# A change to a kernel

A Trainium2 kernel in raw Bass. Each change is traced through the code before it is run; then its result is given, and at the end why.

## The inputs

From the reference program:

~~~python
D_MODEL = 1024
BATCH = 1
SEQ = 1024
DEPTH = 1
N_MLA_HEADS = 4
MLA_NOPE_DIM = 64
MLA_ROPE_DIM = 32
MLA_QK_DIM = MLA_NOPE_DIM + MLA_ROPE_DIM
MLA_V_DIM = 64
MLA_Q_RANK = 384
MLA_KV_RANK = 256
MLA_WIDTH = N_MLA_HEADS * MLA_V_DIM
N_FOX_HEADS = 4
FOX_HEAD_DIM = 64
FOX_WIDTH = N_FOX_HEADS * FOX_HEAD_DIM
FOX_FORGET_BIAS_INIT = 3.0
S5_GROUPS = 16
S5_GROUP_CH = 16
S5_STATE = 64
S5_WIDTH = S5_GROUPS * S5_GROUP_CH
N_BRANCHES = 3
BRANCH_WIDTH = 256
D_FF = 2816
CONV_WIDTH = 3
Q_BLOCK = 128
ROPE_THETA = 10000.0
NORM_EPS = 1e-6
NEG_INF = -1e30
IN_WIDTHS = (MLA_Q_RANK, MLA_KV_RANK, MLA_ROPE_DIM,
             FOX_WIDTH, FOX_WIDTH, FOX_WIDTH, N_FOX_HEADS,
             S5_WIDTH, N_BRANCHES * D_MODEL)
D_IN = sum(IN_WIDTHS)
kernel_name = "hybrid_mla_fox_s5_gated_trunk"
~~~

The reference program's inputs, by name, type and shape:

~~~text
x: float32 [1, 1024, 1024]
positions: int32 [1, 1024]
attn_norm_g: float32 [1, 1024]
w_in: float32 [1, 1024, 4772]
q_lat_norm_g: float32 [1, 384]
w_uq: float32 [1, 384, 4, 96]
kv_lat_norm_g: float32 [1, 256]
w_ukv: float32 [1, 256, 4, 128]
mla_q_norm_g: float32 [1, 96]
mla_k_norm_g: float32 [1, 96]
fox_q_norm_g: float32 [1, 64]
fox_k_norm_g: float32 [1, 64]
fox_f_bias: float32 [1, 4]
s5_lambda_re: float32 [1, 16, 64]
s5_lambda_im: float32 [1, 16, 64]
s5_b_re: float32 [1, 16, 64, 16]
s5_b_im: float32 [1, 16, 64, 16]
s5_c_re: float32 [1, 16, 16, 64]
s5_c_im: float32 [1, 16, 16, 64]
s5_d: float32 [1, 16, 16]
s5_log_step: float32 [1, 16]
s5_w_glu: float32 [1, 256, 256]
s5_b_glu: float32 [1, 256]
w_branch: float32 [1, 3, 256, 1024]
w_out: float32 [1, 1024, 1024]
ffn_norm_g: float32 [1, 1024]
w_up: float32 [1, 1024, 5632]
ffn_conv_w: float32 [1, 3, 5632]
w_down: float32 [1, 2816, 1024]
~~~

## The kernel

This version passes the check below. Parts that the changes do not touch are left out, as marked.

~~~python
from contextlib import ExitStack
import math
import numpy as np
import concourse.bass as bass
from concourse import mybir
F32 = mybir.dt.float32
F32R = mybir.dt.float32r
BF16 = mybir.dt.bfloat16
I32 = mybir.dt.int32
ALU = mybir.AluOpType
ACT = mybir.ActivationFunctionType
AX = mybir.AxisListType
P = 128
T, D, KD = 1024, 1024, 8
TT = T // P
BANK = 512
Q_RANK, KV_RANK = 384, 256
H, NOPE, ROPE = 4, 64, 32
QK = NOPE + ROPE
VD = 64
FH, FD = 4, 64
GR, GC, ST = 16, 16, 64
CH = 8
NCH = T // CH
# ... lines 25 to 28 left out
C_FQ = C_KR + ROPE
C_FK, C_FV = C_FQ + 256, C_FQ + 512
# ... lines 31 to 38 stand in the diff
    def on(self, eng, base=None):
        self.eng, self.base = eng, base
        return self
    def __call__(self, ins):
        ins.then_inc(self.sem, 1)
# ... lines 44 to 48 left out
class Programs:
    def __init__(self, scalar, vector, tensor, gpsimd=None, sync=None, done=None):
        self.scalar, self.vector, self.tensor = scalar, vector, tensor
        self.gpsimd, self.sync, self.done = gpsimd, sync, done
def cols(tensor, off, *dims):
    n = math.prod(dims)
    ap = tensor[:, off:off + n]
    if len(dims) == 1:
        return ap
    names = "abcd"[:len(dims)]
    return ap.rearrange(f"p ({' '.join(names)}) -> p {' '.join(names)}",
                        **{k: v for k, v in zip(names[1:], dims[1:])})
def setup(nc, ctx, ins):
    m = Memory()
    m.nc, m.ctx, m.ins = nc, ctx, ins
    m.sb = lambda name, shape, dt=F32: ctx.enter_context(nc.sbuf_tensor(name, shape, dt))
    m.scope, m.held = ctx.enter_context(ExitStack()), []
    def sem(name):
        m.held.append(m.scope.enter_context(nc.semaphore(name)))
        return m.held[-1]
    m.sem = sem
    m.R = m.sb("split_arena", [P, RW], F32R)
    m.F = m.sb("plain_arena", [P, FW], F32)
    m.ident = m.sb("ident", [P, P])
# ... lines 73 to 80 left out
    m.stat = m.sb("stat", [P, 64])
    m.statb = m.sb("statb", [P, 64])
    m.cidx = m.sb("cidx", [P, P])
    m.ps = ctx.enter_context(nc.psum_tensor("ps", [P, 8, BANK], F32))
# ... lines 85 to 88 left out
    m.scr_gate = nc.dram_tensor("scr_gate", (3 * KD, P, T), F32, kind="Internal").ap()
# ... lines 90 to 99 left out
def f32(ap):
    return ap.bitcast(F32)
class NormAndTurn:
    def __init__(self, m, tag, gain, squares_to, scaled_to):
        self.m, self.gain, self.squares_to, self.scaled_to = m, gain, squares_to, scaled_to
        self.rows = cols(m.F, 0, TT, D)
        self.sq_done, self.ms_done, self.rstd_done, self.scaled, self.turned, self.hi_done, self.done = (
            m.sem(f"{tag}_{n}") for n in ("sq", "ms", "rstd", "scaled", "turned", "hi", "lo"))
        self.ssq, self.rstd, self.expo = m.stat[:, 0:TT], m.stat[:, 8:8 + TT], m.stat[:, 16:16 + TT]
# ... lines 109 to 148 left out
def stage_load_norm_project(m):
# ... lines 150 to 154 left out
    NW = 288
    m.lat = cols(m.F, 0, TT, 672)
    m.fqk = cols(m.F, 5376, TT, 512)
    m.fvf = cols(m.F, 5376 + 4096, TT, 260)
    m.u = cols(m.F, 11552, GR, CH, GC)
    raw = [cols(m.F, 13600 + i * 4 * NW, 4, NW) for i in range(2)]
    W0 = 2 * KD * T
    w_hi = [cols(m.R, W0 + i * 2 * KD * NW, KD, NW) for i in range(2)]
    w_lo = [cols(m.R, W0 + (2 * i + 1) * KD * NW, KD, NW) for i in range(2)]
# ... lines 164 to 167 left out
    def dest(c, t):
        first, n = chunks[c]
# ... lines 170 to 176 left out
    def made(n):
        width = chunks[n // TT][1]
# ... lines 179 to 184 stand in the diff
            for i in range(TT):
                sp.dma_start(nrm.rows[:, i, :], m.ins["x"][0, i * P:(i + 1) * P, :]).then_inc(x_in[i], 16)
            cw = m.ins["ffn_conv_w"][0]
            sp.dma_start(m.vecs[0:44, :].rearrange("f (j c) -> f j c", j=CONV),
                         cw.rearrange("j (f c) -> f j c", c=P)).then_inc(vec_in, 16)
            at = 44
# ... lines 191 to 194 left out
            at = 0
            for v in (m.ins["mla_q_norm_g"], m.ins["mla_k_norm_g"], m.ins["fox_q_norm_g"], m.ins["fox_k_norm_g"], m.ins["fox_f_bias"]):
                n = v.shape[1]
                sp.dma_start(m.rowg[:, at:at + n], v[0].partition_broadcast(P)).then_inc(row_in, 16)
                at += n
            for c, (first, n) in enumerate(chunks):
                for half in range(2):
# ... lines 202 to 207 stand in the diff
            sp.wait_ge(out_act, nch * TT // 2)
            sp.wait_ge(out_dve, nch * TT // 2)
# ... lines 210 to 212 left out
        def _(pool):
# ... lines 214 to 217 left out
            m.pool_step(nc.gpsimd.tensor_copy(m.identb[:], m.ident[:]))
            m.pool_step(nc.gpsimd.memset(m.maskb[:], 0.0))
            nc.gpsimd.affine_select(out=m.maskb[:], in_=m.maskb[:], compare_op=ALU.is_ge, fill=NEG,
# ... lines 221 to 226 stand in the diff
            pe.wait_ge(vec_in, 96)
            for j in range(CONV):
                nc.tensor.transpose(m.ps[:, 5, j * P:j * P + 44], m.vecs[0:44, j * P:(j + 1) * P], m.ident[0:44, 0:44])
            nc.tensor.transpose(m.ps[:, 5, 3 * P:3 * P + 67], m.vecs[0:67, 0:P], m.ident[0:67, 0:67]).then_inc(vec_turned, 1)
# ... lines 231 to 234 left out
            for c, (first, width) in enumerate(chunks):
                pe.wait_ge(w_lo_done, 2 * c + 2)
                for t in range(TT):
                    bank = n % 4
# ... lines 239 to 253 left out
        def _(act):
# ... lines 255 to 260 left out
            def split(c, half):
# ... lines 262 to 265 left out
                nc.scalar.activation(w_hi[c % 2][:, 4 * half:4 * half + 4, 0:n], raw[half][:, :, 0:n], ACT.Copy).then_inc(w_hi_done, 1)
            for c in range(2):
                split(c, 0), split(c, 1)
            for n in range(nch * TT):
                if n % 2 == 0:
                    act.wait_ge(prod, n + 1)
# ... lines 272 to 277 stand in the diff
            nc.vector.tensor_copy(m.conv_w, m.ps[:, 5, 0:3 * P].rearrange("p (j c) -> p j c", j=CONV)[:, :, 0:44]).then_inc(vec_done, 1)
            nc.vector.tensor_copy(m.colv[:, 132:155], m.ps[:, 5, 3 * P + 44:3 * P + 67]).then_inc(vec_done, 1)
# ... lines 280 to 287 left out
            def split(c, half):
                n = chunks[c][1]
                dve.wait_ge(w_hi_done, 2 * c + half + 1)
                hi = w_hi[c % 2][:, 4 * half:4 * half + 4, 0:n]
# ... lines 292 to 295 left out
            for n in range(nch * TT):
# ... lines 297 to 299 left out
                if n % TT == TT - 1 and n // TT + 2 < nch:
                    split(n // TT + 2, 0), split(n // TT + 2, 1)
# ... lines 302 to 336 stand in the diff
            half, j = divmod(i, self.PER_HALF)
            u, h = divmod(half, 2)
# ... lines 339 to 375 stand in the diff
    def copy_out(self, act):
# ... lines 377 to 394 stand in the diff
    nmax, rsum, rinv = m.stat[:, 0:2], m.stat[:, 2:4], m.stat[:, 4:6]
    S = [m.ps[:, 0:2, :].rearrange("p b n -> p (b n)"), m.ps[:, 2:4, :].rearrange("p b n -> p (b n)")]
    fills, after_turn = [], {}
    order = []
# ... lines 399 to 401 left out
    for s in range(ATT_STEPS + 2):
        if s < ATT_STEPS:
            order.append(("s", s))
# ... lines 405 to 411 stand in the diff
            order.append(("qk", s // TT + 1))
    qk_until, t_until = {}, {}
    for what, n in order:
# ... lines 415 to 424 left out
        for what, n in order:
# ... lines 426 to 472 left out
        h, half = divmod(g, 2)
# ... lines 474 to 476 left out
    def scalar(act):
        f = 0
        for what, n in order:
            if what == "f":
                fill.scalar(act, n)
                continue
            if what == "s":
                keys = (n % TT + 1) * P
                fill.copy_made(act)
                act.wait_ge(negmax, n + 1)
                if n >= 2:
                    act.wait_ge(filled, t_until[n - 2])
                    act.wait_ge(rs, n - 1)
                nc.scalar.activation(p_buf[n % 2][:, 0:keys], S[n % 2][:, 0:keys], ACT.Exp, bias=nmax[:, n % 2:n % 2 + 1],
                                     accum_out=rsum[:, n % 2:n % 2 + 1]).then_inc(exped, 1)
                continue
            if what in ("qk", "t"):
                while f < len(fills) and fills[f][0] == ("qk" if what == "qk" else "p") and fills[f][1] == n:
                    act.wait_ge(filled, f + 1)
                    if what == "qk":
                        _, h, w, half = fills[f]
                        if half == 0 and w == 0 and h >= 2:
                            act.wait_ge(scores, (h - 1) * TT)
                        dst = (q_t, k_t)[w][h % 2][0:kd, half * BANK:(half + 1) * BANK]
                        nc.scalar.activation(dst, ps[0:kd, 4 + f % 2, :], ACT.Copy).then_inc(copied, 1)
                    else:
                        _, s, a, c = fills[f]
                        if a == 0 and s >= 2:
                            act.wait_ge(pv, s - 1)
                        nc.scalar.activation(pt_buf[s % 2][:, a * P:(a + c) * P], ps[:, 4 + f % 2, 0:c * P], ACT.Copy).then_inc(copied, 1)
                    f += 1
            if what == "v" and n % 4 == 3:
                g = n // 4
                rows, k, cut = out_rows(g)
                act.wait_ge(pv, n + 1)
# ... lines 512 to 520 stand in the diff
                    dve.wait_ge(exped, n - 1)
                nc.vector.tensor_reduce(nmax[:, n % 2:n % 2 + 1], S[n % 2][:, 0:keys], AX.X, ALU.max, negate=True).then_inc(negmax, 1)
                dve.wait_ge(exped, n + 1)
                nc.vector.reciprocal(rinv[:, n % 2:n % 2 + 1], rsum[:, n % 2:n % 2 + 1]).then_inc(rs, 1)
                dve.wait_ge(rs, n + 1)
                nc.vector.tensor_scalar(p_buf[n % 2][:, 0:keys], p_buf[n % 2][:, 0:keys], rinv[:, n % 2:n % 2 + 1], None,
                                        ALU.mult).then_inc(normed, 1)
            elif what == "v" and n % 4 == 3:
                g = n // 4
                rows, k, cut = out_rows(g)
                dve.wait_ge(o_hi, g + 1)
# ... lines 532 to 540 stand in the diff
    qk = m.fqk.rearrange("p t (g d) -> p (t g) d", d=FD)
    KA = FD + 2
# ... lines 543 to 545 left out
    small = [cols(m.F, 15712 + 32 * i, TT, FH) for i in range(12)]
    z, e, den, s1, s2, acc, tot, pre, cum, ez, one_c, _ = small
    ones = cols(m.F, 16096, P)
    upper = cols(m.F, 16224, P)
    q_t = [cols(m.F, 5376 + i * T, T) for i in range(2)]
    k_t = [cols(m.F, 5376 + (2 + i) * T, T) for i in range(2)]
    p_buf = [cols(m.F, 11552 + i * T, T) for i in range(2)]
    pt_buf = [cols(m.F, 11552 + (2 + i) * T, T) for i in range(2)]
    W0 = 2 * KD * T
    m.br_hi = cols(m.R, W0, 6, T)
    m.br_lo = cols(m.R, W0 + 6 * T, 6, T)
    sq_done, ms_done, rstd_done, const, z_done, e_done, log_done, sum_done, prep = (
        m.sem(f"fox_{n}") for n in ("sq", "ms", "rstd", "const", "z", "e", "log", "sum", "prep"))
# ... lines 559 to 572 stand in the diff
            nc.gpsimd.memset(expo, -0.5).then_inc(const, 1)
            nc.gpsimd.memset(ones, 1.0).then_inc(const, 1)
# ... lines 575 to 591 stand in the diff
            pe.wait_ge(const, 3)
# ... lines 593 to 599 stand in the diff
            step = m.dve_step.on(dve)
            V = nc.vector
# ... lines 602 to 608 stand in the diff
            step(V.tensor_tensor(s1, e, den, ALU.mult))
            step(V.tensor_tensor(s2, s1, s1, ALU.mult))
            step(V.tensor_scalar(acc, s2, 2.0 / 17, 2.0 / 15, ALU.mult, ALU.add))
            for k in (13, 11, 9, 7, 5, 3, 1):
                step(V.tensor_tensor(acc, acc, s2, ALU.mult))
# ... lines 614 to 620 stand in the diff
            dve.wait_ge(sum_done, 1)
# ... lines 622 to 626 left out
            step(V.memset(aug[:, :, 0:FH, FD:FD + 1], 1.0))
# ... lines 628 to 634 stand in the diff
            step(V.tensor_tensor(aug[:, :, 0:FH, 0:FD], sqv[:, :, 0:FH, :],
                                 gq.unsqueeze(1).unsqueeze(1).to_broadcast([P, TT, FH, FD]), ALU.mult))
            V.tensor_tensor(aug[:, :, FH:2 * FH, 0:FD], sqv[:, :, FH:2 * FH, :],
                            gk.unsqueeze(1).unsqueeze(1).to_broadcast([P, TT, FH, FD]), ALU.mult).then_inc(prep, 1)
# ... lines 639 to 647 left out
    V = nc.vector
# ... lines 649 to 651 left out
        step(V.scalar_tensor_tensor(out=ang, in0=turns, scalar=-part, in1=ang, op0=ALU.mult, op1=ALU.add))
    step(V.tensor_scalar(ang, ang, PI32, -PI32, ALU.min, ALU.max))
    step(V.scalar_tensor_tensor(out=absang, in0=ang, scalar=-1.0, in1=ang, op0=ALU.mult, op1=ALU.min))
    return V.tensor_scalar(absang, absang, math.pi / 2, None, ALU.add)
def stage_mla(m):
    nc = m.nc
    lat = cols(m.F, 0, TT, 672)
    lat_t = cols(m.F, 7168, 5, T)
    w_uq = cols(m.F, 15360, 3, H * QK)
    w_ukv = cols(m.F, 16512, 2, H * 2 * NOPE)
    q = cols(m.F, 12288, TT, H, QK)
    kv = cols(m.F, 0, TT, H, 2 * NOPE)
    k = cols(m.F, 7168, TT, H, QK)
    v = cols(m.F, 10240, TT, H, VD)
    lsq = cols(m.F, 12288, TT, Q_RANK)
    sq = cols(m.F, 0, TT * H, QK)
    ang, sin, cos, turns, t1 = (cols(m.F, 5376 + i * 128, TT, ROPE // 2) for i in range(5))
    pos_i, pos8, kr = cols(m.F, 6016, P), cols(m.F, 6144, P), cols(m.F, 6272, TT, ROPE)
    pos_f, inv_freq = cols(m.F, 6528, TT), cols(m.F, 6536, ROPE // 2)
    tmp = [cols(m.F, 15360 + i * 512, TT, H, ROPE // 2) for i in range(2)]
    q_t = [cols(m.F, i * T, T) for i in range(2)]
    k_t = [cols(m.F, (2 + i) * T, T) for i in range(2)]
    p_buf = [cols(m.F, 4096, T), cols(m.F, 15360, T)]
    pt_buf = [cols(m.F, 5120 + i * T, T) for i in range(2)]
    ssq, rstd, expo = m.stat[:, 0:48], m.statb[:, 0:48], cols(m.F, 6560, 48)
    gq, gk = m.rowg[:, 0:QK], m.rowg[:, QK:2 * QK]
    lat_in, w_in, pos_in, const, pos_t, sq_done, ms_done, rstd_done, ang_done, rope_done, scaled, filled, copied, q_prod, kv_prod, q_out, kv_out, prep = (
        m.sem(f"mla_{n}") for n in ("lat_in", "w_in", "pos_in", "const", "pos_t", "sq", "ms", "rstd", "ang", "sincos", "scaled",
                                    "filled", "copied", "q_prod", "kv_prod", "q_out", "kv_out", "prep"))
# ... lines 681 to 714 stand in the diff
            for f in range(10):
                act.wait_ge(filled, f + 1)
                r, half = divmod(f, 2)
                g = m.g_qlat[:, r:r + 1] if r < 3 else m.g_kvlat[:, r - 3:r - 2]
                nc.scalar.activation(lat_t[:, r, half * BANK:(half + 1) * BANK], m.ps[:, f % 4, :], ACT.Copy, scale=g).then_inc(copied, 1)
# ... lines 720 to 732 stand in the diff
                for half in range(2):
                    if f >= 4:
                        pe.wait_ge(copied, f - 3)
                    for j in range(4):
                        tr = nc.tensor.transpose(m.ps[:, f % 4, j * P:(j + 1) * P], lat[:, 4 * half + j, r * P:(r + 1) * P], m.ident[:])
                    tr.then_inc(filled, 1)
                    f += 1
            pe.wait_ge(copied, 10)
            pe.wait_ge(w_in, 32)
            for t in range(TT):
                if t >= 4:
                    pe.wait_ge(q_out, t - 3)
                for r in range(3):
                    mm = nc.tensor.matmul(m.ps[:, t % 4, 0:H * QK], lat_t[:, r, t * P:(t + 1) * P], w_uq[:, r, :], start=(r == 0), stop=(r == 2))
                mm.then_inc(q_prod, 1)
                if t >= 2:
                    pe.wait_ge(kv_out, t - 1)
# ... lines 750 to 756 stand in the diff
            step = m.dve_step.on(dve)
            V = nc.vector
            dve.wait_ge(pos_in, 16)
            V.tensor_copy(pos8[0:TT, :], pos_i.bitcast(I32)[0:TT, :]).then_inc(pos_t, 1)
            step(V.tensor_scalar(gq, gq, float(QK) ** -0.5, None, ALU.mult))
            dve.wait_ge(lat_in, 16)
            for n, (a, b) in enumerate(((0, Q_RANK), (Q_RANK, Q_RANK + KV_RANK))):
                part = lsq[:, :, 0:b - a]
                step(V.tensor_tensor(part, lat[:, :, a:b], lat[:, :, a:b], ALU.mult))
                step(V.tensor_reduce(ssq[:, 8 * n:8 * n + 8], part, AX.X, ALU.add))
# ... lines 767 to 773 stand in the diff
            reduced(nc, step, ang, t1, turns).then_inc(ang_done, 1)
# ... lines 775 to 779 left out
            for t in range(TT):
                dve.wait_ge(kv_prod, t + 1)
                V.tensor_copy(kv[:, t].rearrange("p h d -> p (h d)"), m.ps[:, 4 + t % 2, :]).then_inc(kv_out, 1)
            dve.wait_ge(kv_out, TT)
# ... lines 784 to 796 stand in the diff
                step(V.tensor_tensor(sq, flat, rstd[:, 16:48].unsqueeze(2).to_broadcast([P, TT * H, QK]), ALU.mult))
                step(V.tensor_tensor(flat, sq, g.unsqueeze(1).to_broadcast([P, TT * H, QK]), ALU.mult))
# ... lines 799 to 808 left out
def stage_s5(m):
    nc = m.nc
    J = GR // 2
    u = cols(m.F, 0, GR, CH, GC)
    u_t = cols(m.F, 2048, GR, NCH)
# ... lines 814 to 824 left out
    tmp, rho = cols(m.F, 0, J, NCH), cols(m.F, 1024, J, NCH)
    y = cols(m.F, 12800, CH, GR, GC)
# ... lines 827 to 842 stand in the diff
    cc = [cols(m.F, 15488 + i * 128, J, GC) for i in range(2)]
    d_row = cols(m.F, 15744, GR, GC)
# ... lines 845 to 849 left out
    s = {n: m.sem(f"s5_{n}") for n in names}
    ps = m.ps
# ... lines 852 to 857 stand in the diff
            for i, v in enumerate((m.ins["s5_lambda_re"], m.ins["s5_lambda_im"])):
                sp.dma_start(rows[0:J, i * P:(i + 1) * P], v[0].rearrange("(j g) p -> j (g p)", g=2)).then_inc(s["r_in"], 16)
            sp.dma_start(stp[0:J, 0:2], m.ins["s5_log_step"][0].rearrange("(j g) -> j g", g=2)).then_inc(s["r_in"], 16)
            for i, v in enumerate((m.ins["s5_c_re"], m.ins["s5_c_im"])):
                vj = v[0].rearrange("(j g) h p -> g j h p", g=2)
                for g in range(2):
                    for j in range(J):
                        sp.dma_start(crow[i][j * GC:(j + 1) * GC, g * ST:(g + 1) * ST], vj[g, j]).then_inc(s["c_in"], 16)
            for i, v in enumerate((m.ins["s5_b_re"], m.ins["s5_b_im"])):
                vj = v[0].rearrange("(j g) p h -> g p j h", g=2)
                for g in range(2):
# ... lines 869 to 880 stand in the diff
        def _(pool):
            nc.gpsimd.iota(ki.bitcast(I32), pattern=[[1, 9]], base=0, channel_multiplier=0).then_inc(s["cst"], 1)
# ... lines 883 to 891 stand in the diff
            A(e9, a9, ACT.Exp).then_inc(s["sc9"], 1)
            A(l_im, p9, ACT.Sin).then_inc(s["sc9"], 1)
# ... lines 894 to 906 stand in the diff
                A(dst, ps[:, 4 + f, :].rearrange("p (g s h) -> p g s h", g=4, s=CH), ACT.Gelu_apprx_tanh).then_inc(s["y_cp"], 1)
            for f in range(4):
# ... lines 909 to 912 left out
                A(sg[f % 2], ps[:, 4 + f, :], ACT.Sigmoid, bias=m.b_glu[:, mt:mt + 1]).then_inc(s["g_sg"], 1)
                act.wait_ge(s["g_y"], f + 1)
                A(m.br_hi[:, 4 + mt, half * BANK:(half + 1) * BANK], y_out(f), ACT.Copy).then_inc(s["g_hi"], 1)
# ... lines 916 to 921 stand in the diff
                tr = nc.tensor.transpose(ps[:, 7, i * J:(i + 1) * J], rows[0:J, i * P:(i + 1) * P], I[0:J, 0:J])
            tr.then_inc(s["row_t"], 1)
            pe.wait_ge(s["c_in"], 16 * 4 * J)
            nc.tensor.transpose(ps[:, 6, 0:P], crow[0], I[:])
# ... lines 926 to 934 stand in the diff
                tr = nc.tensor.transpose(ps[:, 4 + n // 4, (n % 4) * P:(n % 4 + 1) * P], w[i][:, j].rearrange("p s h -> p (s h)"), I[:])
                if n % 4 == 3:
                    tr.then_inc(s["w_ps"], 1)
# ... lines 938 to 943 stand in the diff
                nc.tensor.matmul(o, b_rep[0][:, j].rearrange("p s h -> p (s h)"), m_re[:, j, g2, 0:8, :].rearrange("p k h -> p (k h)"), start=True, stop=False)
                mm = nc.tensor.matmul(o, b_rep[1][:, j].rearrange("p s h -> p (s h)"), m_im[:, j, g2, 0:8, :].rearrange("p k h -> p (k h)"), start=False, stop=True)
                if g % 4 == 3:
                    mm.then_inc(s["k_ps"], 1)
            for i in range(2):
                for j in range(J):
                    for g2 in range(2):
# ... lines 951 to 956 stand in the diff
                j, g2 = divmod(g, 2)
# ... lines 958 to 960 left out
                mm = nc.tensor.matmul(o, s_prev[1][:, j, :], m_im[:, j, g2, 1:9, :].rearrange("p k h -> p (k h)"), start=False, stop=True)
# ... lines 962 to 967 stand in the diff
                    st = 4 * half + q
                    tr = nc.tensor.transpose(ps[:, f, q * P:(q + 1) * P], y[:, st, 8 * mt:8 * mt + 8, :].rearrange("p g h -> p (g h)"), I[:])
                tr.then_inc(s["yt_ps"], 1)
            pe.wait_ge(s["yt_cp"], 4)
            pe.wait_ge(s["glu_in"], 16)
            for f in range(4):
                mt, half = divmod(f, 2)
                for k in range(2):
                    rhs = y_t[:, k].rearrange("p c s -> p (c s)")[:, half * BANK:(half + 1) * BANK]
                    mm = nc.tensor.matmul(ps[:, 4 + f, :], w_glu[:, k, mt * P:(mt + 1) * P], rhs, start=(k == 0), stop=(k == 1))
                mm.then_inc(s["g_ps"], 1)
        @block.vector
        def _(dve):
# ... lines 981 to 1122 left out
def stage_combine_out(m):
    nc, ps = m.nc, m.ps
# ... lines 1125 to 1128 left out
    A0, A1 = 2 * KD * T, 2 * KD * T + 12 * T
    rows = cols(m.F, 0, TT, D)
    gate = [cols(m.F, i * T, T) for i in range(UNITS)]
    raw = [cols(m.F, 10240 + i * 2 * P, 2, P) for i in range(2)]
    part = [cols(m.F, 10752 + i * T, T) for i in range(NB)]
    total = [cols(m.F, 13824 + i * T, T) for i in range(2)]
    wo_raw = [cols(m.F, at, D) for at in (15872, 16896, 10752, 11776, 12800)]
    slot = (0, 1, 0, 1, 2, 3, 4, 0)
# ... lines 1137 to 1144 stand in the diff
    gate_in = [m.sem(f"gate_in{i}") for i in range(UNITS)]
    wo_in = [m.sem(f"out_w_in{k}") for k in range(KD)]
    hi_done, lo_done, proj_mm, sig_done, mul_done, add_done, sum_done, mg_hi, mg_lo = (
        m.sem(f"gates_{n}") for n in ("w_hi", "w_lo", "proj", "sigmoid", "mul", "add", "sum", "merged_hi", "merged_lo"))
    wo_hi_done, wo_lo_done, out_mm, x_add, x_in = (m.sem(f"out_{n}") for n in ("w_hi", "w_lo", "mm", "add", "x_in"))
# ... lines 1150 to 1315 left out
    nc, ps = m.nc, m.ps
# ... lines 1317 to 1319 left out
    raw = [cols(m.F, 8192 + i * T, KD, P) for i in range(4)]
# ... lines 1321 to 1324 left out
    w_hi = [cols(m.R, W0 + 2 * i * T, KD, P) for i in range(4)]
    w_lo = [cols(m.R, W0 + (2 * i + 1) * T, KD, P) for i in range(4)]
    a_hi, a_lo = cols(m.R, W0 + 8 * T, 2, T), cols(m.R, W0 + 10 * T, 2, T)
    d_hi, d_lo = cols(m.R, W0 + 12 * T, 2, D), cols(m.R, W0 + 14 * T, 2, D)
    w_in = [m.sem(f"up_in{i}") for i in range(4)]
    wd_in = [m.sem(f"down_in{i}") for i in range(2)]
    (hi_done, lo_done, up_mm, scaled, conv_mid, conv_done, silu_done, gated_done, a_hi_done, a_lo_done, d_hi_done, d_lo_done,
     down_mm, add_done, stored) = (m.sem(f"ffn_{n}") for n in (
         "w_hi", "w_lo", "up", "scaled", "conv_mid", "conv", "silu", "gated", "a_hi", "a_lo", "d_hi", "d_lo", "down", "add", "stored"))
# ... lines 1334 to 1491 left out
~~~

## The check

Each version is built for the chip and then run in the instruction-level simulator with its race detector on. The run must end, and the outputs must be finite and agree with the reference within bounds. A version can fail by a data race, a semaphore race, a deadlock, NaN or inf, wrong values, a read of memory that it has not written, or a refusal by the build. The simulator fills memory that was never written with NaN and refuses most reads of bytes that still belong to an earlier tile.

## Change 1, to the kernel above

~~~diff
--- before.py
+++ after.py
@@ -31,8 +31,8 @@
 C_F = C_FQ + 768
 C_U = C_F + FH
 C_G = C_U + 256
-RW = 132 * 256
-FW = 70 * 256
+RW = 128 * 256
+FW = 74 * 256
 class Chain:
     def __init__(self, sem):
         self.sem, self.n = sem, 0
@@ -179,6 +179,7 @@
         src = m.ps[:, n % 4, 0:width]
         return src.rearrange("p (g h) -> p g h", h=GC) if chunks[n // TT][0] == C_U else src
     nch = len(chunks)
+    m.gate_fill = GateFill(m, GATE_PLAN)
     with nc.Block() as block:
         @block.sync
         def _(sp):
@@ -202,6 +203,8 @@
                     if c >= 1:
                         sp.wait_ge(w_lo_done, 2 * (c - 1) + half + 1)
                     sp.dma_start(raw[half][:, :, 0:n], w_src[:, 4 * half:4 * half + 4, first:first + n]).then_inc(raw_in[half], 16)
+            m.gate_fill.load(sp)
+            m.gate_fill.load(sp)
             sp.wait_ge(out_act, 3 * TT // 2)
             sp.wait_ge(out_dve, 3 * TT // 2)
             sp.dma_start(m.scr_lat, m.lat.rearrange("p a b -> p (a b)")).then_inc(spill, 16)
@@ -221,6 +224,7 @@
                                     base=0, pattern=[[-1, P]], channel_multiplier=1).then_inc(const, 1)
             pool.wait_ge(const, 1)
             nrm.powers(pool)
+            m.gate_fill.gpsimd(pool, 1)
         @block.tensor
         def _(pe):
             pe.wait_ge(const, 1)
@@ -272,6 +276,7 @@
                     nc.scalar.activation(dest(n // TT, n % TT), made(n), ACT.Copy).then_inc(out_act, 1)
                 if n % TT == TT - 1 and n // TT + 2 < nch:
                     split(n // TT + 2, 0), split(n // TT + 2, 1)
+            m.gate_fill.split_hi(act, 0)
         @block.vector
         def _(dve):
             dve.wait_ge(vec_turned, 1)
@@ -302,35 +307,36 @@
             dve.wait_ge(row_in, 80)
 class GateFill:
     PER_HALF = 3 * KD
-    def __init__(self, m, tag, first, count, early):
-        self.m, self.first, self.total = m, first, count * 2 * self.PER_HALF
-        self.count, self.early = count, 2 * early
-        self.raw, self.stage = cols(m.F, 16384, KD, P), cols(m.F, 17408, BANK)
-        at = 2 * KD * T + 12 * T
+    def __init__(self, m, plan):
+        self.m = m
+        self.banks = [banks[i % len(banks)] for units, banks in plan for i in range(2 * units)]
+        self.count = len(self.banks) // 2
+        at = 2 * KD * T
+        self.raw, self.stage = cols(m.F, 17920, KD, P), cols(m.F, 17408, BANK)
+        at += 12 * T
         self.w_hi = [cols(m.R, at + 2 * i * T, KD, P) for i in range(2)]
         self.w_lo = [cols(m.R, at + (2 * i + 1) * T, KD, P) for i in range(2)]
         self.w_in, self.hi, self.lo, self.half_mm, self.out, self.stored = (
-            m.sem(f"{tag}_gate_{n}") for n in ("w_in", "hi", "lo", "mm", "out", "stored"))
-        self.at = {"pe": 0, "act": 0, "dve": 0}
-        self.copied = 0
+            m.sem(f"gate_{n}") for n in ("w_in", "hi", "lo", "mm", "out", "stored"))
+        self.at = {"pe": 0, "act": 0}
+        self.copied = self.split = self.loaded = self.saved = 0
         self.w_src = m.ins["w_in"][0].rearrange("(k p) n -> p k n", p=P)
-    def bank(self, half):
-        return 6 if half < self.early and half % 2 == 0 else 7
-    def load(self, sp, u):
+    def load(self, sp):
+        u, self.loaded = self.loaded, self.loaded + 1
         if u < self.count:
-            d, n = divmod(self.first + u, 3)
+            d, n = divmod(u, 3)
             if u:
                 sp.wait_ge(self.lo, u)
             sp.dma_start(self.raw, self.w_src[:, :, C_G + n * D + d * P:C_G + n * D + (d + 1) * P]).then_inc(self.w_in, 16)
-    def sync(self, sp):
-        self.load(sp, 0)
-        self.load(sp, 1)
-        for u in range(self.count):
-            self.load(sp, u + 2)
+    def sync(self, sp, units):
+        for _ in range(units):
+            u, self.saved = self.saved, self.saved + 1
+            self.load(sp)
             for half in range(2):
                 sp.wait_ge(self.out, 2 * u + half + 1)
-                sp.dma_start(self.m.scr_gate[self.first + u][:, half * BANK:(half + 1) * BANK], self.stage).then_inc(self.stored, 16)
-        sp.wait_ge(self.stored, 32 * self.count)
+                sp.dma_start(self.m.scr_gate[u][:, half * BANK:(half + 1) * BANK], self.stage).then_inc(self.stored, 16)
+    def all_stored(self, eng):
+        eng.wait_ge(self.stored, 32 * self.count)
     def tensor(self, pe, n):
         m, nc = self.m, self.m.nc
         for i in range(self.at["pe"], self.at["pe"] + n):
@@ -339,37 +345,32 @@
             k, which = divmod(j, 3)
             if j == 0:
                 pe.wait_ge(self.lo, u + 1)
-                if half > (half < self.early):
-                    pe.wait_ge(self.out, half - (half < self.early))
+                before = [b for b in range(half) if self.banks[b] == self.banks[half]]
+                if before:
+                    pe.wait_ge(self.out, before[-1] + 1)
             w = (self.w_hi, self.w_hi, self.w_lo)[which][u % 2]
             src = (m.h_hi, m.h_lo, m.h_hi)[which]
-            mm = nc.tensor.matmul(m.ps[:, self.bank(half), :], w[:, k, :], src[:, k, h * BANK:(h + 1) * BANK], start=(j == 0), stop=(j == self.PER_HALF - 1))
+            mm = nc.tensor.matmul(m.ps[:, self.banks[half], :], w[:, k, :], src[:, k, h * BANK:(h + 1) * BANK], start=(j == 0), stop=(j == self.PER_HALF - 1))
             if j == self.PER_HALF - 1:
                 mm.then_inc(self.half_mm, 1)
         self.at["pe"] += n
-    def events(self, name, n):
-        out = []
-        for i in range(self.at[name], self.at[name] + n):
-            half, j = divmod(i, self.PER_HALF)
-            if j == 0:
-                if half and name == "act" and ("copy", half - 1) not in out and self.copied < half:
-                    out.append(("copy", half - 1))
-                if half == 0:
-                    out.append(("split", 0))
-                if half % 2 == 0 and half // 2 + 1 < self.count:
-                    out.append(("split", half // 2 + 1))
-        self.at[name] += n
-        return out
     def scalar(self, act, n):
         m, nc = self.m, self.m.nc
-        for what, u in self.events("act", n):
-            if what == "copy":
+        for i in range(self.at["act"], self.at["act"] + n):
+            half, j = divmod(i, self.PER_HALF)
+            if j:
+                continue
+            if self.copied < half:
                 self.copy_out(act)
-                continue
+            if half % 2 == 0:
+                self.split_hi(act, half // 2 + 1)
+        self.at["act"] += n
+    def split_hi(self, act, u):
+        if u < self.count:
             act.wait_ge(self.w_in, 16 * (u + 1))
             if u >= 2:
                 act.wait_ge(self.half_mm, 2 * (u - 1))
-            nc.scalar.activation(self.w_hi[u % 2], self.raw, ACT.Copy).then_inc(self.hi, 1)
+            self.m.nc.scalar.activation(self.w_hi[u % 2], self.raw, ACT.Copy).then_inc(self.hi, 1)
     def copy_made(self, act):
         while (self.copied + 1) * self.PER_HALF <= self.at["act"]:
             self.copy_out(act)
@@ -377,18 +378,23 @@
         act.wait_ge(self.half_mm, self.copied + 1)
         if self.copied:
             act.wait_ge(self.stored, 16 * self.copied)
-        self.m.nc.scalar.activation(self.stage, self.m.ps[:, self.bank(self.copied), :], ACT.Copy).then_inc(self.out, 1)
+        self.m.nc.scalar.activation(self.stage, self.m.ps[:, self.banks[self.copied], :], ACT.Copy).then_inc(self.out, 1)
         self.copied += 1
-    def vector(self, dve, n):
-        for _, u in self.events("dve", n):
-            dve.wait_ge(self.hi, u + 1)
-            self.m.nc.vector.tensor_tensor(self.w_lo[u % 2], self.raw, f32(self.w_hi[u % 2]), ALU.subtract).then_inc(self.lo, 1)
-    def finish(self, act):
-        while self.copied < 2 * self.count:
-            self.copy_out(act)
-        assert set(self.at.values()) <= {self.total, self.at["pe"]}
+    def gpsimd(self, pool, n):
+        for u in range(self.split, min(self.split + n, self.count)):
+            pool.wait_ge(self.hi, u + 1)
+            self.m.nc.gpsimd.tensor_tensor(self.w_lo[u % 2], self.raw, f32(self.w_hi[u % 2]), ALU.subtract).then_inc(self.lo, 1)
+        self.split += n
+FOX_PREP, MLA_FIRST, MLA_PREP, S5_FIRST, S5_SECOND = 3, 2, 5, 3, 3
+ATT_FILL = (12, 12, 8, 4, 4, 4, 2, 2)
+FOX_UNITS = FOX_PREP + H
+MLA_UNITS = MLA_FIRST + MLA_PREP + H
+S5_UNITS = S5_FIRST + S5_SECOND
+assert FOX_UNITS + MLA_UNITS + S5_UNITS == 3 * KD
+UNIT = 2 * GateFill.PER_HALF
+GATE_PLAN = ((FOX_PREP, (6, 7)), (H, (7,)), (MLA_FIRST + MLA_PREP, (6, 7)), (H, (7,)), (S5_UNITS, (0, 1)))
 ATT_STEPS = H * TT
-def attention(m, tag, kd, q_of, k_of, v_of, q_t, k_t, p_buf, pt_buf, branch, ready, fill, n_fill):
+def attention(m, tag, kd, q_of, k_of, v_of, q_t, k_t, p_buf, pt_buf, branch, ready, fill):
     nc, ps = m.nc, m.ps
     scores, negmax, exped, normed, filled, copied, pv, o_hi, o_lo, rs = (
         m.sem(f"{tag}_{n}") for n in ("scores", "negmax", "exp", "norm", "filled", "copied", "pv", "o_hi", "o_lo", "recip"))
@@ -405,7 +411,7 @@
         if 1 <= s <= ATT_STEPS:
             order.append(("t", s - 1))
         if s < ATT_STEPS:
-            order.append(("f", (s + 1) * n_fill // ATT_STEPS - s * n_fill // ATT_STEPS))
+            order.append(("f", ATT_FILL[s % TT]))
         if s >= 2:
             order.append(("v", s - 2))
         if q_of is not None and s % TT == 5 and s // TT + 1 < H:
@@ -512,9 +518,7 @@
                 nc.scalar.activation(m.br_hi[rows, k, cut], ps[rows, 6, :], ACT.Copy).then_inc(o_hi, 1)
     def vector(dve):
         for what, n in order:
-            if what == "f":
-                fill.vector(dve, n)
-            elif what == "s":
+            if what == "s":
                 keys = (n % TT + 1) * P
                 dve.wait_ge(scores, n + 1)
                 if n >= 2:
@@ -532,9 +536,6 @@
                 nc.vector.tensor_tensor(m.br_lo[rows, k, cut], ps[rows, 6, :], f32(m.br_hi[rows, k, cut]),
                                         ALU.subtract).then_inc(o_lo, 1)
     return Programs(scalar, vector, tensor)
-FOX_UNITS = 11
-MLA_UNITS = 3 * KD - FOX_UNITS
-MLA_PREP_UNITS = 5
 def stage_fox(m):
     nc = m.nc
     ndim = 2 * TT * FH
@@ -559,14 +560,13 @@
     gq, gk, fb = m.rowg[:, 192:256], m.rowg[:, 256:320], m.rowg[:, 320:324]
     def ready(pe):
         pe.wait_ge(prep, 1)
-    fill = GateFill(m, "fox", 0, FOX_UNITS, 3)
-    UNIT = 2 * GateFill.PER_HALF
+    fill = m.gate_fill
     att = attention(m, "fox", KA, lambda h, t: aug[:, t, h, :], lambda h, t: aug[:, t, FH + h, :],
-                    lambda h, j: m.fvf[:, j, h * FD:(h + 1) * FD], q_t, k_t, p_buf, pt_buf, 1, ready, fill, (FOX_UNITS - 3) * UNIT)
+                    lambda h, j: m.fvf[:, j, h * FD:(h + 1) * FD], q_t, k_t, p_buf, pt_buf, 1, ready, fill)
     with nc.Block() as block:
         @block.sync
         def _(sp):
-            fill.sync(sp)
+            fill.sync(sp, FOX_UNITS)
         @block.gpsimd
         def _(pool):
             m.pool_step.on(pool)
@@ -575,17 +575,18 @@
             pool.wait_ge(const, 2)
             nc.gpsimd.affine_select(out=upper, in_=ones, compare_op=ALU.is_ge, fill=0.0, base=0,
                                     pattern=[[1, P]], channel_multiplier=-1).then_inc(const, 1)
+            fill.gpsimd(pool, 2)
             pool.wait_ge(ms_done, 1)
             nc.gpsimd.tensor_tensor(rstd, ssq, expo, ALU.pow).then_inc(rstd_done, 1)
+            fill.gpsimd(pool, FOX_UNITS - 2)
         @block.scalar
         def _(act):
-            fill.scalar(act, UNIT // 2)
             act.wait_ge(z_done, 1)
             nc.scalar.activation(e, ez, ACT.Exp).then_inc(e_done, 1)
             nc.scalar.activation(sq, qk, ACT.Square).then_inc(sq_done, 1)
-            fill.scalar(act, 3 * UNIT - UNIT // 2)
+            fill.scalar(act, FOX_PREP * UNIT)
             att.scalar(act)
-            fill.finish(act)
+            fill.copy_made(act)
         @block.tensor
         def _(pe):
             fill.tensor(pe, UNIT)
@@ -593,7 +594,7 @@
             pe.wait_ge(log_done, 1)
             nc.tensor.matmul(m.ps[:, 5, 0:32], upper, z.rearrange("p t h -> p (t h)"), start=True, stop=True)
             nc.tensor.matmul(m.ps[:, 5, 32:64], ones, z.rearrange("p t h -> p (t h)"), start=True, stop=True).then_inc(sum_done, 1)
-            fill.tensor(pe, 2 * UNIT)
+            fill.tensor(pe, (FOX_PREP - 1) * UNIT)
             att.tensor(pe)
         @block.vector
         def _(dve):
@@ -602,7 +603,6 @@
             step(V.tensor_tensor(z, m.fvf[:, :, 256:260], fb.unsqueeze(1).to_broadcast([P, TT, FH]), ALU.add))
             V.scalar_tensor_tensor(out=ez, in0=z, scalar=-1.0, in1=z, op0=ALU.mult, op1=ALU.min).then_inc(z_done, 1)
             step(V.tensor_scalar(gq, gq, float(FD) ** -0.5, None, ALU.mult))
-            fill.vector(dve, UNIT)
             dve.wait_ge(e_done, 1)
             step(V.tensor_scalar(den, e, 2.0, None, ALU.add))
             step(V.reciprocal(den, den))
@@ -614,7 +614,6 @@
                 step(V.tensor_scalar(acc, acc, 2.0 / k, None, ALU.add))
             step(V.tensor_tensor(acc, acc, s1, ALU.mult))
             V.scalar_tensor_tensor(out=z, in0=z, scalar=0.0, in1=acc, op0=ALU.min, op1=ALU.subtract).then_inc(log_done, 1)
-            fill.vector(dve, UNIT)
             dve.wait_ge(sq_done, 1)
             step(V.tensor_reduce(ssq, sq, AX.X, ALU.add))
             V.tensor_scalar(ssq, ssq, 1.0 / FD, EPS, ALU.mult, ALU.add).then_inc(ms_done, 1)
@@ -628,7 +627,6 @@
             step(V.tensor_copy(aug[:, :, 0:FH, FD + 1], cum))
             step(V.tensor_scalar(aug[:, :, FH:2 * FH, FD], cum, -1.0, None, ALU.mult))
             step(V.memset(aug[:, :, FH:2 * FH, FD + 1:FD + 2], 1.0))
-            fill.vector(dve, UNIT)
             dve.wait_ge(rstd_done, 1)
             step(V.tensor_tensor(sq, qk, rstd.unsqueeze(2).to_broadcast([P, ndim, FD]), ALU.mult))
             sqv = sq.rearrange("p (t g) d -> p t g d", g=2 * FH)
@@ -681,34 +679,32 @@
     pos_t_done = m.sem("mla_pos_t_done")
     def ready(pe):
         pe.wait_ge(prep, 1)
-    fill = GateFill(m, "mla", FOX_UNITS, MLA_UNITS, MLA_PREP_UNITS)
-    UNIT = 2 * GateFill.PER_HALF
+    fill = m.gate_fill
     att = attention(m, "mlaa", QK, lambda h, t: q[:, t, h, :], lambda h, t: k[:, t, h, :],
-                    lambda h, j: v[:, j, h, :], q_t, k_t, p_buf, pt_buf, 0, ready, fill,
-                    (MLA_UNITS - MLA_PREP_UNITS) * UNIT)
+                    lambda h, j: v[:, j, h, :], q_t, k_t, p_buf, pt_buf, 0, ready, fill)
     NQF = 3 * 2
     with nc.Block() as block:
         @block.sync
         def _(sp):
+            sp.dma_start(pos_i.bitcast(I32)[0:TT, :], m.ins["positions"][0].rearrange("(i p) -> i p", p=P)).then_inc(pos_in, 16)
             sp.dma_start(lat.rearrange("p a b -> p (a b)"), m.scr_lat).then_inc(lat_in, 16)
             sp.dma_start(w_uq, m.ins["w_uq"][0].rearrange("(k p) h d -> p k (h d)", p=P)).then_inc(w_in, 16)
             sp.dma_start(w_ukv, m.ins["w_ukv"][0].rearrange("(k p) h d -> p k (h d)", p=P)).then_inc(w_in, 16)
-            sp.dma_start(pos_i.bitcast(I32)[0:TT, :], m.ins["positions"][0].rearrange("(i p) -> i p", p=P)).then_inc(pos_in, 16)
-            sp.wait_ge(kv_out, TT)
-            fill.sync(sp)
+            fill.sync(sp, MLA_UNITS)
         @block.gpsimd
         def _(pool):
             nc.gpsimd.memset(expo, -0.5).then_inc(const, 1)
             for j, f in enumerate(INV_FREQ):
                 nc.gpsimd.memset(inv_freq[:, j:j + 1], f).then_inc(const, 1)
             pool.wait_ge(const, 1 + len(INV_FREQ))
+            fill.gpsimd(pool, 1)
             for n, (a, b) in enumerate(((0, 16), (16, 48), (16, 48))):
                 pool.wait_ge(ms_done, n + 1)
-                if n == 2:
-                    a, b = 16, 48
                 nc.gpsimd.tensor_tensor(rstd[:, a:b], ssq[:, a:b], expo[:, a:b], ALU.pow).then_inc(rstd_done, 1)
+                fill.gpsimd(pool, (MLA_FIRST, 2, MLA_UNITS - MLA_FIRST - 3)[n])
         @block.scalar
         def _(act):
+            fill.scalar(act, MLA_FIRST * UNIT)
             act.wait_ge(ang_done, 1)
             nc.scalar.activation(sin, ang, ACT.Sin).then_inc(rope_done, 1)
             nc.scalar.activation(cos, turns, ACT.Sin).then_inc(rope_done, 1)
@@ -720,13 +716,15 @@
             for t in range(TT):
                 act.wait_ge(q_prod, t + 1)
                 nc.scalar.activation(q[:, t].rearrange("p h d -> p (h d)"), m.ps[:, t % 4, 0:H * QK], ACT.Copy).then_inc(q_out, 1)
-            fill.scalar(act, MLA_PREP_UNITS * UNIT)
+            fill.scalar(act, MLA_PREP * UNIT)
             att.scalar(act)
-            fill.finish(act)
+            fill.copy_made(act)
         @block.tensor
         def _(pe):
+            fill.tensor(pe, UNIT)
             pe.wait_ge(pos_t, 1)
-            nc.tensor.transpose(m.ps[:, 7, 0:TT], pos8[0:TT, :], m.ident[0:TT, 0:TT]).then_inc(pos_t_done, 1)
+            nc.tensor.transpose(m.ps[:, 5, 0:TT], pos8[0:TT, :], m.ident[0:TT, 0:TT]).then_inc(pos_t_done, 1)
+            fill.tensor(pe, (MLA_FIRST - 1) * UNIT)
             pe.wait_ge(scaled, 2)
             f = 0
             for r in range(5):
@@ -750,7 +748,7 @@
                 for r in range(2):
                     mm = nc.tensor.matmul(m.ps[:, 4 + t % 2, :], lat_t[:, 3 + r, t * P:(t + 1) * P], w_ukv[:, r, :], start=(r == 0), stop=(r == 1))
                 mm.then_inc(kv_prod, 1)
-            fill.tensor(pe, MLA_PREP_UNITS * UNIT)
+            fill.tensor(pe, MLA_PREP * UNIT)
             att.tensor(pe)
         @block.vector
         def _(dve):
@@ -767,7 +765,7 @@
                 ins = V.tensor_scalar(ssq[:, 8 * n:8 * n + 8], ssq[:, 8 * n:8 * n + 8], 1.0 / (b - a), EPS, ALU.mult, ALU.add)
                 ins.then_inc(ms_done, 1) if n else step(ins)
             dve.wait_ge(pos_t_done, 1)
-            step(V.tensor_copy(pos_f, m.ps[:, 7, 0:TT]))
+            step(V.tensor_copy(pos_f, m.ps[:, 5, 0:TT]))
             dve.wait_ge(const, 1 + len(INV_FREQ))
             step(V.tensor_copy(t1, pos_f.unsqueeze(2).to_broadcast([P, TT, ROPE // 2])))
             step(V.tensor_tensor(ang, t1, inv_freq.unsqueeze(1).to_broadcast([P, TT, ROPE // 2]), ALU.mult))
@@ -784,13 +782,11 @@
             step(V.tensor_copy(k[:, :, :, 0:NOPE], kv[:, :, :, 0:NOPE]))
             step(V.tensor_copy(k[:, :, :, NOPE:QK], kr.unsqueeze(2).to_broadcast([P, TT, H, ROPE])))
             step(V.tensor_copy(v, kv[:, :, :, NOPE:]))
-            fill.vector(dve, UNIT)
             dve.wait_ge(q_out, TT)
             dve.wait_ge(rope_done, 2)
             for n, (a, g) in enumerate(((k, gk), (q, gq))):
                 flat = a.rearrange("p t h d -> p (t h) d")
                 step(V.tensor_tensor(sq, flat, flat, ALU.mult))
-                fill.vector(dve, (MLA_PREP_UNITS - 1) // 2 * UNIT)
                 step(V.tensor_reduce(ssq[:, 16:48], sq, AX.X, ALU.add))
                 V.tensor_scalar(ssq[:, 16:48], ssq[:, 16:48], 1.0 / QK, EPS, ALU.mult, ALU.add).then_inc(ms_done, 1)
                 dve.wait_ge(rstd_done, 2 + n)
@@ -827,16 +823,16 @@
     y_t = cols(m.F, 8704, 2, NCH, CH)
     w_glu = cols(m.F, 0, 2, GR * GC)
     sg = [cols(m.F, 512 + i * BANK, BANK) for i in range(2)]
-    at = [16896]
+    at = [16640]
     def small(*dims):
         n = math.prod(dims)
         at[0] += n
-        assert at[0] <= FW
+        assert at[0] <= 17408
         return cols(m.F, at[0] - n, *dims)
     b = [small(J, GC), small(J, GC)]
     p9, a9, t9, e9, l_re, l_im = (small(J, 9) for _ in range(6))
-    lre, lim, stp, a1, th, tt, ta, q_re, q_im, den, t8 = (small(J) for _ in range(11))
-    ki, mask16 = small(9), small(GC)
+    lre, lim, stp, a1, th, tt, ta, q_re, q_im, den = (small(J) for _ in range(10))
+    t8, ki, mask16 = m.stat[:, 0:J], m.stat[:, J:J + 9], m.stat[:, 32:32 + GC]
     crow = [m.vecs[:, i * P:(i + 1) * P] for i in range(2)]
     rows = cols(m.F, 14848, 3 * P)
     bb = [cols(m.F, 15232 + i * 128, J, GC) for i in range(2)]
@@ -852,6 +848,7 @@
     cidx_keep = m.cidx[:]
     def y_out(f):
         return cols(m.F, 1536 + f * BANK, BANK)
+    fill = m.gate_fill
     with nc.Block() as block:
         @block.sync
         def _(sp):
@@ -869,12 +866,15 @@
                     sp.dma_start(b[i][g * ST:(g + 1) * ST], vj[g]).then_inc(s["p_in"], 16)
             sp.dma_start(d_row.rearrange("p g h -> p (g h)"), m.ins["s5_d"][0].rearrange("g h -> (g h)").partition_broadcast(P)).then_inc(s["p_in"], 16)
             sp.dma_start(u.rearrange("p g s h -> p (g s h)"), m.scr_u).then_inc(s["u_in"], 16)
+            fill.sync(sp, S5_FIRST)
             sp.wait_ge(s["k_cp"], 4)
             sp.wait_ge(s["zero"], 1)
             for kap in range(CH):
                 lag = (CH - 1 - kap) * GC
                 r = slice(kap * GC, (kap + 1) * GC)
                 sp.dma_start(toep[r, :, lag:], kk[r, :, 0:CH * GC - lag]).then_inc(s["toep_in"], 16)
+            fill.sync(sp, S5_SECOND)
+            fill.all_stored(sp)
             sp.wait_ge(s["s_rdy"], 1)
             sp.dma_start(w_glu, m.ins["s5_w_glu"][0].rearrange("(k p) n -> p k n", p=P)).then_inc(s["glu_in"], 16)
         @block.gpsimd
@@ -883,9 +883,11 @@
             nc.gpsimd.iota(cidx.bitcast(I32), pattern=[[1, NCH]], base=0, channel_multiplier=0).then_inc(s["cst"], 1)
             nc.gpsimd.memset(m_re.rearrange("p a b c d -> p (a b c d)"), 0.0).then_inc(s["cst"], 1)
             nc.gpsimd.memset(m_im.rearrange("p a b c d -> p (a b c d)"), 0.0).then_inc(s["cst"], 1)
+            fill.gpsimd(pool, S5_UNITS - 1)
         @block.scalar
         def _(act):
             A = nc.scalar.activation
+            fill.scalar(act, UNIT // 2)
             act.wait_ge(s["row_c"], 3)
             A(stp, stp, ACT.Exp).then_inc(s["exp1"], 1)
             act.wait_ge(s["ang9"], 2)
@@ -894,13 +896,17 @@
             A(l_re, t9, ACT.Sin).then_inc(s["sc9"], 1)
             for f in range(4):
                 act.wait_ge(s["u_ps"], f + 1)
-                A(u_t[:, 4 * f:4 * f + 4, :].rearrange("p g c -> p (g c)"), ps[:, f, :], ACT.Copy).then_inc(s["u_cp"], 1)
+                A(u_t[:, 4 * f:4 * f + 4, :].rearrange("p g c -> p (g c)"), ps[:, 2 + f, :], ACT.Copy).then_inc(s["u_cp"], 1)
+            fill.scalar(act, S5_FIRST * UNIT - UNIT // 2)
+            fill.copy_made(act)
             for f in range(4):
                 act.wait_ge(s["w_ps"], f + 1)
                 A(w_t[f // 2][:, 4 * (f % 2):4 * (f % 2) + 4, :].rearrange("p j c -> p (j c)"), ps[:, 4 + f, :], ACT.Copy).then_inc(s["w_cp"], 1)
             act.wait_ge(s["tab_a"], 1)
             A(tab[1], tab[1], ACT.Sin).then_inc(s["tab_s"], 1)
             A(tab[0], tab[0], ACT.Sin).then_inc(s["tab_s"], 1)
+            fill.scalar(act, S5_SECOND * UNIT)
+            fill.copy_made(act)
             for f in range(4):
                 act.wait_ge(s["y_ps"], f + 1)
                 dst = y[:, :, 4 * f:4 * f + 4, :].rearrange("p s g h -> p g s h")
@@ -916,6 +922,7 @@
         @block.tensor
         def _(pe):
             I = m.ident
+            fill.tensor(pe, UNIT // 2)
             pe.wait_ge(s["step_b"], 1)
             pe.wait_ge(s["r_in"], 48)
             for i in range(3):
@@ -926,9 +933,11 @@
             nc.tensor.transpose(ps[:, 6, P:2 * P], crow[1], I[:]).then_inc(s["row_t"], 1)
             pe.wait_ge(s["u_in"], 16)
             for g in range(GR):
-                tr = nc.tensor.transpose(ps[:, g // 4, (g % 4) * P:(g % 4 + 1) * P], u[:, g].rearrange("p s h -> p (s h)"), I[:])
+                tr = nc.tensor.transpose(ps[:, 2 + g // 4, (g % 4) * P:(g % 4 + 1) * P], u[:, g].rearrange("p s h -> p (s h)"), I[:])
                 if g % 4 == 3:
                     tr.then_inc(s["u_ps"], 1)
+            fill.tensor(pe, S5_FIRST * UNIT - UNIT // 2)
+            pe.wait_ge(s["u_cp"], 4)
             pe.wait_ge(s["w_rdy"], 1)
             for n in range(2 * J):
                 i, j = divmod(n, J)
@@ -938,6 +947,7 @@
             pe.wait_ge(s["u_cp"], 4)
             pe.wait_ge(s["b_rdy"], 1)
             pe.wait_ge(s["w_cp"], 4)
+            pe.wait_ge(fill.out, 2 * (FOX_UNITS + MLA_UNITS + S5_FIRST))
             for g in range(GR):
                 j, g2 = divmod(g, 2)
                 o = ps[:, g // 4, (g % 4) * P:(g % 4 + 1) * P]
@@ -951,6 +961,8 @@
                         mm = nc.tensor.matmul(ps[g2 * ST:(g2 + 1) * ST, 4 + 2 * i + j // 4, (j % 4) * P:(j % 4 + 1) * P],
                                               w_t[i][:, j, g2 * ST:(g2 + 1) * ST], u_t[:, 2 * j + g2, :], start=True, stop=True)
                 mm.then_inc(s["x_ps"], 1)
+            pe.wait_ge(s["k_cp"], 4)
+            fill.tensor(pe, S5_SECOND * UNIT)
             pe.wait_ge(s["toep_in"], 16 * CH)
             pe.wait_ge(s["s_rdy"], 1)
             for g in range(GR):
@@ -962,6 +974,7 @@
                 if g % 4 == 3:
                     mm.then_inc(s["y_ps"], 1)
             pe.wait_ge(s["y_cp"], 4)
+            pe.wait_ge(fill.out, 6 * KD)
             for f in range(4):
                 mt, half = divmod(f, 2)
                 for q in range(4):
@@ -1137,8 +1150,8 @@
     freed_by = (None, None, 1, 2, None, None, None, 3)
     wo_hi = [cols(m.R, A1 + 2 * k * D if k < 2 else A0 + 2 * (k - 2) * D, D) for k in range(KD)]
     wo_lo = [cols(m.R, (A1 + 2 * k * D if k < 2 else A0 + 2 * (k - 2) * D) + D, D) for k in range(KD)]
-    w_hi = [cols(m.R, A1 + 4 * D + 2 * i * 2 * P, 2, P) for i in range(2)]
-    w_lo = [cols(m.R, A1 + 4 * D + (2 * i + 1) * 2 * P, 2, P) for i in range(2)]
+    w_hi = [cols(m.R, (KD - 1) * T + 2 * i * 2 * P, 2, P) for i in range(2)]
+    w_lo = [cols(m.R, (KD - 1) * T + (2 * i + 1) * 2 * P, 2, P) for i in range(2)]
     scaled_to = cols(m.F, TT * D, TT, D)
     nrm = NormAndTurn(m, "ffnn", m.g_ffn, lambda i: scaled_to[:, i, :], scaled_to)
     w_in = [m.sem(f"branch_w_in{i}") for i in range(2)]
~~~

### Trace

1. The hunks in order:
- `RW` 33792 to 32768, `FW` 17920 to 18944.
- The load stage creates `m.gate_fill`, issues two `load(sp)`, `gpsimd(pool, 1)` and `split_hi(act, 0)`.
- `GateFill` gets one shared object: `raw` F 17920, `stage` F 17408, weights R 28672, a bank list, six semaphores, and the low part on Pool instead of Vector.
- Constants `FOX_UNITS`, `ATT_FILL`, `GATE_PLAN`.
- Attention fill counts follow `ATT_FILL`; the Vector fill goes.
- Fox: Pool does the splits, the first `fill.scalar` goes, `finish` becomes `copy_made`.
- MLA: the `positions` DMA moves first, `sp.wait_ge(kv_out, TT)` is removed, two units run first, the position transpose moves to bank 5.
- S5: small tiles at F 16640, `t8`, `ki`, `mask16` in `m.stat`, u transposes in banks 2..5, six fill units in banks 0 and 1.
- Combine: `w_hi`/`w_lo` move to R 7168.

2. Arena ends. R: 28672 + 4*1024 = 32768 = `RW`. F: `raw` ends at 17920 + 1024 = 18944 = `FW`. FFN: if its left-out `W0` is 2*KD*T, as in the other stages, `d_lo` ends at 16384 + 16*1024 = 32768. Combine's `wo_raw` ends at 17920. The arenas total 32768 + 18944 = 51712 columns against 51712 before, so SBUF use is unchanged.

3. Plan arithmetic. Units are 3+4 = 7, 2+5+4 = 11 and 6, total 24 = 3*KD. `ATT_FILL` sums to 12+12+8+4+4+4+2+2 = 48 = `UNIT` per head, so four heads give four units. Bank list: halves 0..5 alternate 6,7; 6..13 are 7; 14..27 alternate 6,7; 28..35 are 7; 36..47 alternate 0,1. Both the PE and the copy index this list, so they agree.

4. Load stage. `load` u=0 has no wait; u=1 does `sp.wait_ge(self.lo, 1)`. ScalarE's `split_hi(act, 0)` waits `w_in` 16, then Pool waits `hi` 1 and increments `lo`. The raw weight DMAs are already issued before sp blocks, so no cycle arises. The second `raw` write follows both readers, because `lo` follows `hi`. The load-stage weights end at R 16384 + 9216 = 25600, below 28672.

5. Fox, first trips. PE halves 0 and 1 go into banks 6 and 7 with `lo` 1 already produced. ScalarE at half 0 calls `split_hi(1)` (`w_in` 32); at half 1 it copies half 0; at half 2 it copies half 1 and runs `split_hi(2)`, waiting `half_mm` 2. Does Pool, holding for `hi` 3 before its power op, close a cycle? Its `fill.gpsimd(pool, 2)` needs only ScalarE and the first PE unit; the Square that feeds `ms_done` precedes the fill on ScalarE. No cycle. PE half 2 waits `out` 1, half 3 waits `out` 2.

6. Fox, middle and last. Half 6 is in bank 7, `before[-1]` is 5, so it waits `out` 6; `copy_made` at the first "s" supplies it. Half 7 waits `out` 7, copied at attention step 2 before its fill. ScalarE at half 12 runs `split_hi(7)`, and Pool has 1 + 2 + 5 = 8 splits, units 0..7. After attention, `at["act"]` = 336 = 14*24, so `copy_made` copies half 13. Sync's seventh trip issues `load` u=8 after `lo` 8, then stores halves 12 and 13. Counts agree. The old closing `sp.wait_ge(self.stored, 32 * self.count)` is gone here, so the store of half 13 need not have completed when sp leaves its Fox program.

7. MLA addresses under early filling. The question: was `kv_out` guarding anything that still overlaps the fill buffers? Tiles: `w_uq` = F 15360 + 3*384 = 16512. `w_ukv = cols(m.F, 16512, 2, H * 2 * NOPE)` holds 2*512 = 1024 columns, so F 16512..17536. `stage` is `cols(m.F, 17408, BANK)`, F 17408..17920. They share F 17408..17536, which is 128 columns: columns 384..511 of `w_ukv` row k=1, head 3. The diff does not move `w_ukv`. `raw` at 17920 is clear of it.

8. Who touches the shared columns. sp issues `sp.dma_start(w_ukv, ...).then_inc(w_in, 16)` with no wait for the fill, then `fill.sync`. ScalarE begins with `fill.scalar(act, MLA_FIRST * UNIT)`, halves 14..17: at half 15 it copies half 14, at half 16 half 15, at half 17 half 16. Each copy writes all of `stage` and waits only `half_mm` and `stored`: for half 14 these are `half_mm` 15 and `stored` 224. The PE's half 14 waits `lo` 8 and its bank's earlier `out`. None of these waits the MLA `w_in`, whose only printed waiter is PE's `pe.wait_ge(w_in, 32)`, after the `lat_t` transposes. Is the DMA write ordered with the copy through sp's queue? sp issues it before the MLA fill's stores, but the Trainium skill's DMA page states that DMAs on one queue are not ordered in completion, and `stored` 224, which the half-14 copy waits for, counts only the stores of halves 0..13, all issued before this load. So the DMA write of `w_ukv` and the ScalarE write of `stage` are unordered. The store of half 13 also reads `stage` with no printed wait before the `w_ukv` DMA overwrites it.

9. Consequence in values. PE reads `w_ukv[:, r, :]` for the kv projection after `scaled` 2 and `w_in` 32. If the copies of halves 14..16 land last, head 3's value columns 448..511 and its key columns 384..447 use gate outputs as weights for k=1. The removed `sp.wait_ge(kv_out, TT)` held back the raw loads in this region; nothing replaces it for `stage`.

10. Remaining MLA. The transpose for positions goes to bank 5, fills to 6 and 7, so no bank is shared. Pool splits: 1 + 2 + 2 + 6 = 11, units 8..18, matching ScalarE's `split_hi(18)` at half 34. The angle tiles at F 5376..6608 do not touch 17408.

11. S5 addresses. Small tiles: 256 + 6*72 + 10*8 = 768, so 16640..17408, exactly the assert limit and clear of `stage`. `m.stat` uses 0..8, 8..17 and 32..48, disjoint. Banks: u transposes use 2..5, fill 0 and 1; `pe.wait_ge(fill.out, 2 * 21)` guards the kernel matmuls in banks 0..3, and `k_cp` 4 guards the return to banks 0 and 1. Combine's R 7168..8192 depends on left-out lines, as does whether the semaphore scope is reset between stages; neither is guessed at.

12. Weighing. The units, banks and counters agree; the failure is the 128-column overlap of `stage` with `w_ukv`. Unordered accesses exist there on every schedule, before the damaged weights can reach any output. A race report on F 17408..17536 early in the MLA stage is the expected first failure, with wrong values only behind it.

Verdict before the run: it fails with a data race (chance of passing: 4 in 100).

### Result

The version failed with a data race.

~~~text
RaceCondition: Single-core race (core 0)
WRITE(plain_arena) without proper synchronization with prior op WRITE(plain_arena) that updates mla_w_in to 32, but this WRITE only waited on mla_w_in >= 0. The prior op is SDMA packets on HWDGE queue of SP (qSPDynamicHW) engines 0,1,2,3,4,5,6,7,8,9,10,11,12,13,14,15 (#61 on engine 0).
Prior Instruction I-3708 :  SP DMACopy out=[dt.float32@plain_arena_set+16512:[[18944, 128], [512, 2], [1, 512]]] in=[dt.float32@in_w_ukv_set:[[512, 128], [65536, 2], [1, 512]]] queue=qSPDynamicHW mode=Copy oob_is_err=True cce_op=AluOpType.bypass single_packet=False ant_dge_precooked=True  update:S[mla_w_in]+=16
Current Instruction I-3830 : ACT Activation wait:S[gate_stored]>=224 out=[dt.float32@plain_arena_set+17408:[[18944, 128], [1, 512]]] in=[dt.float32@ps_set+3072:[[4096, 128], [1, 512]], 0, 1, 0] func=ActivationFunctionType.Copy  update:S[gate_out]++1
~~~

## Trying a fix

Steps 7 and 8 found this: I-3708 is the `w_ukv` load at `plain_arena` 16512, two rows of 512; I-3830 is the half-14 copy into `stage` at 17408, waiting `gate_stored` 224, never `mla_w_in`. The rows need disjoint space; columns 6608..7168 are free until `pt_buf` is written.

~~~diff
--- before.py
+++ after.py
@@ -657,5 +657,5 @@
     lat_t = cols(m.F, 7168, 5, T)
     w_uq = cols(m.F, 15360, 3, H * QK)
-    w_ukv = cols(m.F, 16512, 2, H * 2 * NOPE)
+    w_ukv = [cols(m.F, at, H * 2 * NOPE) for at in (16512, 6608)]
     q = cols(m.F, 12288, TT, H, QK)
     kv = cols(m.F, 0, TT, H, 2 * NOPE)
@@ -690,5 +690,7 @@
             sp.dma_start(lat.rearrange("p a b -> p (a b)"), m.scr_lat).then_inc(lat_in, 16)
             sp.dma_start(w_uq, m.ins["w_uq"][0].rearrange("(k p) h d -> p k (h d)", p=P)).then_inc(w_in, 16)
-            sp.dma_start(w_ukv, m.ins["w_ukv"][0].rearrange("(k p) h d -> p k (h d)", p=P)).then_inc(w_in, 16)
+            ukv_src = m.ins["w_ukv"][0].rearrange("(k p) h d -> k p (h d)", p=P)
+            for r in range(2):
+                sp.dma_start(w_ukv[r], ukv_src[r]).then_inc(w_in, 16)
             fill.sync(sp, MLA_UNITS)
         @block.gpsimd
@@ -737,5 +739,5 @@
                     f += 1
             pe.wait_ge(copied, 10)
-            pe.wait_ge(w_in, 32)
+            pe.wait_ge(w_in, 48)
             for t in range(TT):
                 if t >= 4:
@@ -747,5 +749,5 @@
                     pe.wait_ge(kv_out, t - 1)
                 for r in range(2):
-                    mm = nc.tensor.matmul(m.ps[:, 4 + t % 2, :], lat_t[:, 3 + r, t * P:(t + 1) * P], w_ukv[:, r, :], start=(r == 0), stop=(r == 1))
+                    mm = nc.tensor.matmul(m.ps[:, 4 + t % 2, :], lat_t[:, 3 + r, t * P:(t + 1) * P], w_ukv[r], start=(r == 0), stop=(r == 1))
                 mm.then_inc(kv_prod, 1)
             fill.tensor(pe, MLA_PREP * UNIT)
~~~

Row 0 ends at 17024, below `stage`; row 1 fills 6608..7120, between `expo` and `lat_t`. Three weight DMAs now raise `mla_w_in` to 48, which the PE awaits. `pt_buf[1]` overwrites row 1 only after `filled` follows the kv matmuls. The arena total is unchanged. The main risk is a second fault in the S5 or combine stage, whose tiles are partly left out; a pass is likely. Chance of passing: 80 in 100.

The patched version passed the check.

The run confirms that disjoint rows remove the race, and no further fault appeared in the stages behind it; the patched version was not run on a chip. The patch cures the fault: the early fill and the dropped `kv_out` wait stay, and the wait of 48 only counts the third weight load. It gives up one larger DMA for two. The printed lines show no second tile to mend.

## Why change 1 failed

The rule is the one the trace takes from the Trainium skill's DMA page: a DMA's full completion count proves that its data has landed, and a later writer of the same bytes has to be ordered behind that DMA.

Before the change, PE filled after the projections, so `half_mm` put each copy into `stage` behind the `w_ukv` reads, and `kv_out` held back the raw loads.

On a chip (not run), copies landing last would spoil the weights.

The trace in hindsight. The trace's verdict and the forecast were right. Steps 7 and 8 decided it.

Step 5 has a false word: "needs only ScalarE and the first PE unit". `split_hi(2)` also needs `w_in` 48 from sp, the copy before it needs `stored` 16, and ScalarE first waits Vector's `z_done`. Its finding of no cycle still holds.

Step 8's second concern, half 13's store against the `w_ukv` DMA, is not shown by the message; the patched version no longer has the shared bytes. Steps 2 and 11 left FFN's `W0` and Combine's R columns open because of left-out lines; the passing run found no fault there.

To carry over. When background work is moved so that it can overlap a stage's own loads, or a wait is dropped, compare the ranges of its staging tiles with every tile of that stage, including those the diff does not move, and find what orders the accesses in each overlap.
